# A change to a kernel

A Trainium2 kernel in Tile. Each change is traced through the code before it is run; then its result is given, and at the end why.

## The inputs

From the reference program:

~~~python
D_MODEL = 1024
BATCH = 1
SEQ = 2048
DEPTH = 2
N_A_LAYERS = DEPTH // 2
N_B_LAYERS = DEPTH - N_A_LAYERS
CHUNK = 128
A_EXPAND = 2
A_WIDTH = A_EXPAND * D_MODEL
A_GROUPS = 16
A_GROUP_DIM = A_WIDTH // A_GROUPS
HEAD_DIM = 64
N_Q_HEADS = D_MODEL // HEAD_DIM
N_KV_HEADS = max(1, N_Q_HEADS // 8)
Q_PER_KV = N_Q_HEADS // N_KV_HEADS
B_WIDTH = N_Q_HEADS * HEAD_DIM
KV_WIDTH = N_KV_HEADS * HEAD_DIM
WINDOW = 128
ROPE_THETA = 10000.0
EPS = 1e-5
kernel_name = "yoco_gmlp_swa_sink_hybrid"
_drawn_inputs = setup_inputs
def setup_inputs(seed: int = 0) -> dict:
    key = jax.random.key(seed)
    ks = jax.random.split(key, 20)
    f32 = jnp.float32
    nrm = lambda k, shp, sc: jax.random.normal(k, shp, f32) * sc
    return {
        "x": nrm(ks[0], (BATCH, SEQ, D_MODEL), 1.0),
        "a_norm_g": 1.0 + nrm(ks[1], (N_A_LAYERS, D_MODEL), 0.02),
        "a_w_in": nrm(ks[2], (N_A_LAYERS, D_MODEL, 3 * A_WIDTH), D_MODEL ** -0.5),
        "a_ln_g": 1.0 + nrm(ks[3], (N_A_LAYERS, A_WIDTH), 0.02),
        "a_ln_b": nrm(ks[4], (N_A_LAYERS, A_WIDTH), 0.02),
        "a_ws": nrm(ks[5], (N_A_LAYERS, A_GROUPS, CHUNK, CHUNK), 0.5 * CHUNK ** -0.5),
        "a_bs": 1.0 + nrm(ks[6], (N_A_LAYERS, A_GROUPS, CHUNK), 0.02),
        "a_w_out": nrm(ks[7], (N_A_LAYERS, A_WIDTH, D_MODEL), 0.5 * A_WIDTH ** -0.5),
        "kv_norm_g": 1.0 + nrm(ks[8], (D_MODEL,), 0.02),
        "w_kv": nrm(ks[9], (D_MODEL, 2 * KV_WIDTH), D_MODEL ** -0.5),
        "b_kv": nrm(ks[10], (2 * KV_WIDTH,), 0.02),
        "b_norm_g": 1.0 + nrm(ks[11], (N_B_LAYERS, D_MODEL), 0.02),
        "b_w_in": nrm(ks[12], (N_B_LAYERS, D_MODEL, 2 * B_WIDTH), D_MODEL ** -0.5),
        "b_bq": nrm(ks[13], (N_B_LAYERS, B_WIDTH), 0.02),
        "b_sinks": nrm(ks[14], (N_B_LAYERS, N_Q_HEADS), 1.0),
        "b_w_out": nrm(ks[15], (N_B_LAYERS, B_WIDTH, D_MODEL), B_WIDTH ** -0.5),
        "final_norm_g": 1.0 + nrm(ks[16], (D_MODEL,), 0.02),
    }
def setup_inputs(seed=0):
    import zlib
    import numpy as np
    out = dict(_drawn_inputs(seed))
    spreads = {}
    factors = {'a_norm_g': 5.861,
     'a_ln_g': 8.0,
     'a_ln_b': 8.0,
     'a_bs': 8.0,
     'kv_norm_g': 8.0,
     'b_kv': 4.956,
     'b_norm_g': 8.0,
     'b_bq': 8.0,
     'b_sinks': 64.0,
     'final_norm_g': 8.179}
    for name, (base, spread) in spreads.items():
        noise = np.random.default_rng([zlib.crc32(name.encode()), seed]).standard_normal(out[name].shape)
        drawn = base * np.exp(spread * noise) if base else spread * noise
        out[name] = __import__('jax').numpy.asarray(drawn.astype(out[name].dtype))
    for name, factor in factors.items():
        out[name] = (out[name] * factor).astype(out[name].dtype)
    return out
~~~

## The kernel

This version passes the check below. Parts that the changes do not touch are left out, as marked.

~~~python
import heapq
from collections import deque
from contextlib import ExitStack
import numpy as np
import concourse.bass as bass
import concourse.tile as tile
from concourse import mybir
from concourse._compat import with_exitstack
from concourse.masks import make_identity
F32 = mybir.dt.float32
F32R = mybir.dt.float32r
I32 = mybir.dt.int32
AF = mybir.ActivationFunctionType
ALU = mybir.AluOpType
P = 128
S = 2048
D = 1024
KD = D // P
TB = 512
NB = S // TB
TT = TB // P
AW = 2048
NJ = AW // P
NQ = 4
HD = 64
RING = 9
EPS = 1e-5
SC = HD ** -0.5
NEG = -3.0e38
TH = 2
# ... lines 31 to 37 stand in the diff
RN1 = 4
RN2 = 5
TAIL1 = 3
TAIL2 = 4
TAIL_POOL = ()
GATE_ENG = 'V'
STEPS = ("11", "12", "s2", "s1", "s3", "s4", "22")
PLAIN = ("11", "12", "21", "22")
# ... lines 46 to 56 stand in the diff
def trunk(ctx: ExitStack, tc: tile.TileContext, xT, wv, wug, wao, wkv, wqg, wbo, wbn, wsT, bs, gains, lngb,
          bq, bkv, sinks, rot, rotT, masks, out):
    nc = tc.nc
    V, A, G, PE = nc.vector, nc.scalar, nc.gpsimd, nc.tensor
    glob = ctx.enter_context(tc.tile_pool(name="glob", bufs=1))
    xcg = ctx.enter_context(tc.tile_pool(name="xcg", bufs=1))
    sm = ctx.enter_context(tc.tile_pool(name="sm", bufs=6))
    psum = ctx.enter_context(tc.tile_pool(name="psum", bufs=8, space=bass.MemoryType.PSUM))
    dram = ctx.enter_context(tc.tile_pool(name="dram", bufs=1, space=bass.MemoryType.DRAM))
    hD = [[dram.tile([P, TB], F32, name=f"h{b}_{k}", tag=f"h{b}_{k}") for k in range(KD)] for b in range(NB)]
    rD = [dram.tile([P, TB], F32, name=f"r{b}", tag=f"r{b}") for b in range(NB)]
    pD = [[dram.tile([P, TB], F32, name=f"p{b}_{k}", tag=f"p{b}_{k}") for k in range(KD)] for b in range(NB)]
    rxD = [dram.tile([P, TB], F32, name=f"rx{b}", tag=f"rx{b}") for b in range(NB)]
    vD = [[dram.tile([P, 2 * TT, 512], F32, name=f"v{i}_{c}", tag=f"v{i}_{c}") for c in range(4)] for i in range(2)]
    wscD = [dram.tile([P, 4, 2, P], F32, name=f"wsc{q}", tag=f"wsc{q}") for q in range(4)]
# ... lines 72 to 79 stand in the diff
        nc.sync.dma_start(dst, src)
    def slot(dt=F32):
        return gen[0].tile([P, TB], dt, name="s", tag="s")
    def bank():
        return psum.tile([P, 512], F32, name="ps", tag="ps")
    ident = glob.tile([P, P], F32, name="ident")
    make_identity(nc, ident)
    ident_r = glob.tile([P, P], F32R, name="ident_r")
# ... lines 88 to 99 left out
    A.activation(warm, neghalf, AF.Square)
# ... lines 101 to 103 left out
    def split(hi, lo, src, lo_eng=None):
        A.copy(hi, src)
        (lo_eng or V).tensor_tensor(lo, src, hi.bitcast(F32), ALU.subtract)
    def mm3(ps, ah, al, bh, bl, first, last):
        PE.matmul(ps, ah, bh, start=first, stop=False)
        PE.matmul(ps, ah, bl, start=False, stop=False)
        PE.matmul(ps, al, bh, start=False, stop=last)
    def mm3c(ps, ah, al, bh, bl, first):
        PE.matmul(ps, ah, bh, start=first, stop=False, skip_group_check=True)
        PE.matmul(ps, ah, bl, start=False, stop=False, skip_group_check=True)
        PE.matmul(ps, al, bh, start=False, stop=True, skip_group_check=True)
    now = [0]
    events = []
    def at(when, fn):
        heapq.heappush(events, (when, len(seq), fn))
        seq.append(0)
    seq = []
    def after(n, fn):
        at(now[0] + n, fn)
# ... lines 123 to 126 left out
    order = []
    for i in range(2):
        if i == 0:
            order += [wv[c // 2, 2 * (c % 2) + k // 4, k % 4] for c in range(4) for _ in range(2) for k in range(KD)]
        else:
            order += [wv[g, PLAIN.index(n), k] if n in PLAIN else sumD[2 * g + k // 2][int(n[1]) - 1][:, k % 2, :]
                      for g in range(2) for n in STEPS for k in range(4)]
        order += [(n, wug, j) for j0 in (0, 1, 2, 3, 8, 9, 10, 11) for n in STEPS for j in (j0, j0 + 4)]
        order += [(n, wao, j) for j0 in (0, 2, 4, 6) for n in STEPS for j in (j0, j0 + 1)]
    for b in range(NB):
# ... lines 137 to 143 stand in the diff
                order += wqgD[2 * i:2 * i + 2]
            elif kind == "g":
                order.append(wqgD[8 + 2 * i + j])
    order += [wbo[i] for i in range(8)]
    ready = deque()
    wraw = [None]
    pos = [0]
    wtag = [0]
    def fetch():
        if pos[0] >= len(order):
            return
        src = order[pos[0]]
        pos[0] += 1
        if isinstance(src, tuple) or src.shape[-1] == 512:
            ready.append(fetch_a(src))
            return
        w = xcg.tile([P, 2048], F32R, name="w", tag=("s2h", "s2l", "s1h", "s1l")[wtag[0] % 4])
        wtag[0] += 1
        wh, wl = w[:, :1024], w[:, 1024:]
        if src.shape[-1] == 2048:
            G.dma_start(w, src)
        else:
            for z in range(2):
                zs = slice(z * 512, (z + 1) * 512)
                raw = slot()
                load(raw, src[:, zs])
                split(wh[:, zs], wl[:, zs], raw)
        ready.append((wh, wl))
    units = {}
    def fetch_a(src):
        def rd(src):
            t = wraw[0].tile([P, 512], F32, name="w_raw", bufs=RAW_A)
            load(t, src)
# ... lines 177 to 190 left out
        if n == "12":
            u["12"] = rd(q[1])
            w = split_a(u["12"])
            G.tensor_tensor(u["22"], u["21"], u["22"], ALU.add)
            G.tensor_tensor(u["21"], u["11"], u["21"], ALU.subtract)
            G.tensor_tensor(u["11"], u["22"], u["11"], ALU.subtract)
            G.tensor_tensor(u["12"], u["12"], u["11"], ALU.subtract)
# ... lines 198 to 204 left out
    def weights():
        while len(ready) < LOOKAHEAD:
            if pos[0] >= len(order):
# ... lines 208 to 210 left out
    def sumsq_step(acc, src, eng=G):
        sq = slot()
        A.activation(sq, src, AF.Square)
        if acc is None:
            return sq
        eng.tensor_tensor(acc, acc, sq, ALU.add)
        return acc
    def by_token(mean, n):
        dg = slot()[:, :n * P].rearrange("p (c t) -> p c t", c=n)
        idb = ident[:, None, :].broadcast_to([P, n, P])
        V.tensor_tensor(dg, mean.rearrange("p (c t) -> p c t", c=n), idb, ALU.mult)
        m4 = sm.tile([P, n], F32, name="m4")
        V.tensor_reduce(m4, dg, mybir.AxisListType.X, ALU.add)
        V.tensor_scalar(m4, m4, EPS, None, ALU.add)
        r4 = sm.tile([P, n], F32, name="r4")
        G.tensor_tensor(r4, m4, neghalf.broadcast_to([P, n]), ALU.pow)
        return r4, dg, idb
    def rnorm(acc, done, wait=RN1, wait2=RN2, on_r4=None):
        ah, al = slot(F32R), slot(F32R)
        split(ah, al, acc, G)
        def first():
            ps = bank()
            PE.matmul(ps, inv_r, ah, start=True, stop=False)
            PE.matmul(ps, inv_r, al, start=False, stop=True)
            r4, _, idb = by_token(ps, TT)
# ... lines 236 to 254 left out
            after(wait2, second)
        after(wait, first)
    def proj(xh, xl):
        wh, wl = weights()
        ps = bank()
# ... lines 260 to 266 left out
    def hn_steps(b, hh, hl):
        box = []
# ... lines 269 to 288 left out
    with ExitStack() as actx:
# ... lines 290 to 298 left out
        def new_set(n):
            pool = xca if n in ("s3", "s4", "22") else xcg
            X[n] = [pool.tile([P, 4 * TB], F32R, name="x" + z, tag=n + z) for z in "hl"]
        def load_set(key, n):
            tiles = []
            for k in range(4):
                t = slot()
                load(t, setD[key][n][:, k])
                tiles.append(t)
            def second():
                new_set(n)
                for k in range(4):
                    ks = slice(k * TB, (k + 1) * TB)
                    split(X[n][0][:, ks], X[n][1][:, ks], tiles[k])
            after(1, second)
        def combos(q11, q12, q21, q22, key, k):
            put = lambda n, t: G.dma_start(setD[key][n][:, k], t)
            put("11", q11)
            put("12", q21)
            put("s4", q22)
            yield
            t1, t2 = slot(), slot()
            G.tensor_tensor(t1, q12, q11, ALU.subtract)
            put("s1", t1)
            G.tensor_tensor(t2, q22, t1, ALU.subtract)
            put("s2", t2)
            yield
            t3, t4 = slot(), slot()
            G.tensor_tensor(t3, q22, q12, ALU.subtract)
            put("s3", t3)
            G.tensor_tensor(t4, q21, t2, ALU.subtract)
            put("22", t4)
            yield
        def load_consts(q):
            w, c = slot(), slot()
            w3 = w.rearrange("p (j t) -> p j t", j=4)
            load(w3, wsT[:, 4 * q:4 * q + 4, :])
            load(c, bs[q * 512:(q + 1) * 512].partition_broadcast(P))
            def first():
                G.affine_select(out=w3, in_=w3, pattern=[[0, 4], [1, P]], base=0, channel_multiplier=-1,
                                compare_op=ALU.is_ge, fill=0.0)
            def second():
                ps = bank()
                PE.matmul(ps, ones, w, start=True, stop=True)
                for i in range(4):
                    ts, j = slice(i * P, (i + 1) * P), 4 * q + i
                    V.scalar_tensor_tensor(c[:, ts], ps[:, ts], ln_b[:, j:j + 1], c[:, ts], ALU.mult, ALU.add)
                for i, z in enumerate((w, c)):
                    G.dma_start(wscD[q][:, :, i, :], z.rearrange("p (j t) -> p j t", j=4))
            after(2, first)
            after(5, second)
        def stat_steps(b):
            acc = [None]
            tiles = {}
            def fetch_x(k):
                tiles[k] = slot()
                load(tiles[k], xT[b, k])
            def step(k):
                acc[0] = sumsq_step(acc[0], tiles.pop(k), V)
                if k == KD - 1:
                    rnorm(acc[0], lambda r: G.dma_start(rxD[b], r))
            return [lambda k=k: (k < KD and fetch_x(k), k > 1 and step(k - 2)) for k in range(KD + 2)]
        def x_steps(sb, k, tag):
            qs, its = [], []
            def begin():
                if sb == 0:
                    t = xcg.tile([P, 2048], F32, name="xq", tag=tag)
                    qs.extend(t[:, i * TB:(i + 1) * TB] for i in range(4))
                else:
                    qs.extend(slot() for _ in range(4))
                if sb:
                    for i, z in enumerate(qs):
                        load(z, xT[2 + i // 2, k + 4 * (i % 2)])
                    rs.extend(slot() for _ in range(2))
                    for h in range(2):
                        load(rs[h], rxD[2 + h])
                else:
                    rs.extend(r0[h] for h in range(2))
            rs = []
            def norm(i):
                h, n = i // 2, k + 4 * (i % 2)
                if sb:
# ... lines 381 to 387 stand in the diff
                norm(2 * h + 1)
            def step():
                if not its:
# ... lines 391 to 420 stand in the diff
            z = i % 2
# ... lines 422 to 430 stand in the diff
                def fourth():
                    for i, t in enumerate((hi.bitcast(F32), w)):
                        G.dma_start(dst[:, i * 1024 + z * 512:i * 1024 + (z + 1) * 512], t)
                after(1, fourth)
            after(6, third)
        def chain_of(width, product, keep, done, on_step):
            a = [bank() for _ in range(width)]
            product(a, "11", True)
            p1 = keep(a, 11)
            on_step(0)
            c = [bank() for _ in range(width)]
            product(c, "12", True)
            done(11, c, p1)
# ... lines 444 to 447 left out
            c = [bank() for _ in range(width)]
# ... lines 449 to 452 left out
            done(22, a, p5)
            on_step(4)
            product(c, "s4", False)
            done(12, c, u2)
            on_step(5)
            product(a, "22", False)
            done(21, a, None)
            on_step(6)
        def copies(banks, quarter):
            out = []
            for ps in banks:
                t = slot()
                A.copy(t, ps)
                out.append(t)
            return out
        def by_columns(banks, n, first):
            xh, xl = X[n]
            for ps in banks:
                wh, wl = weights()
                for k in range(4):
                    cs, ts = slice(k * P, (k + 1) * P), slice(k * TB, (k + 1) * TB)
                    mm3c(ps, wh[:, cs], wl[:, cs], xh[:, ts], xl[:, ts], first and k == 0)
                half()
        def by_tokens(banks, n, first):
            xh, xl = X[n]
            for k in range(4):
                wh, wl = weights()
                for t, ps in enumerate(banks):
                    ts = slice(k * TB + t * P, k * TB + (t + 1) * P)
                    mm3c(ps, xh[:, ts], xl[:, ts], wh, wl, first and k == 0)
                half()
        def vphase(sb):
            st = [sm.tile([P, 4, 6], F32, name="bst", bufs=16) for _ in range(2 * TT)]
            for g in range(2):
                def done(quarter, banks, old):
                    col, ch = 2 * g + quarter // 10 - 1, TT * (quarter % 10 - 1)
                    for t, ps in enumerate(banks):
                        if old:
                            v = old[t]
                            V.tensor_tensor(v, ps, v, ALU.add)
                        else:
                            v = slot()
                            A.copy(v, ps)
                        V.bn_stats(st[ch + t][:, col, :], v)
                        G.dma_start(vD[sb][col][:, ch + t, :], v)
                chain_of(TT, by_tokens, copies, done, lambda s: None)
            return moments(st)
        def vphase_first():
            st = [sm.tile([P, 4, 6], F32, name="bst", bufs=16) for _ in range(2 * TT)]
            for c in range(4):
                for h in range(2):
                    banks = [bank() for _ in range(TT)]
                    for k in range(KD):
                        wh, wl = weights()
                        for t, ps in enumerate(banks):
                            ts = slice(t * P, (t + 1) * P)
                            mm3(ps, fx[h, k][0][:, ts], fx[h, k][1][:, ts], wh, wl, k == 0, k == KD - 1)
                        half()
                    for t, ps in enumerate(banks):
                        v = slot()
                        A.activation(v, ps, AF.Copy, scale=r4[h][:, t:t + 1])
                        A.dma_start(vD[0][c][:, TT * h + t, :], v)
# ... lines 515 to 545 left out
        def ug_pair(sb, kh, jj, ln, pend, next_set, ahead):
            js = (8 * kh + jj, 8 * kh + jj + 4)
            us, sgs = [[None, None] for _ in js], [[None, None] for _ in js]
            vs = []
            def done(quarter, banks, old):
                h = quarter % 10 - 1
                for i, ps in enumerate(banks):
                    if quarter == 21:
                        t = slot()
                        A.activation(t, ps, AF.Silu)
                    else:
                        t = old[i]
                        V.tensor_tensor(t, ps, t, ALU.add)
                        if quarter == 22:
                            A.activation(t, t, AF.Silu)
                    (us if quarter < 20 else sgs)[i][h] = t
            def on_step(s):
                if pend:
                    gate(pend, ln, s)
                if s == 4:
                    vs.extend(load_v(sb, j) for j in js)
# ... lines 567 to 572 left out
            chain_of(2, by_columns, copies, done, on_step)
            return dict(js=js, us=us, sgs=sgs, vs=vs, key=(f"Y{kh}_", sb), jj=jj)
        def gate(pend, ln, s):
            if s < 2:
                mix(pend["js"][s], ln, *pend["vs"][s], pend["us"][s], pend["sgs"][s])
# ... lines 578 to 583 left out
        def res_loads(sb, kh, m, quarter):
            out = []
            for n in (2 * m, 2 * m + 1):
                b, n = 2 * sb + quarter % 10 - 1, n + 4 * (quarter // 10 - 1)
                t = slot()
                load(t, pD[b][n] if kh else xT[b, n])
                out.append(t)
            return out
        def out_pair(sb, kh, m, acc, next_set, pend, ln, res, ahead):
            ns = (2 * m, 2 * m + 1)
            def keep(banks, quarter):
                out = res.pop(quarter)
                for ps, t in zip(banks, out):
                    V.tensor_tensor(t, ps, t, ALU.add)
                return out
            def done(quarter, banks, old):
                if old is None:
                    old = keep(banks, quarter)
                else:
                    for ps, t in zip(banks, old):
                        V.tensor_tensor(t, ps, t, ALU.add)
                for i, t in enumerate(old):
                    b, n = 2 * sb + quarter % 10 - 1, ns[i] + 4 * (quarter // 10 - 1)
                    if kh == 0:
                        G.dma_start(pD[b][n], t)
                    else:
                        G.dma_start(hD[b][n], t)
                        acc[b % 2] = sumsq_step(acc[b % 2], t)
            def on_step(s):
                if pend:
                    gate(pend, ln, s)
                if s in (0, 1, 4):
                    q = {0: 12, 1: 22, 4: 21}[s]
                    res[q] = res_loads(sb, kh, m, q)
# ... lines 618 to 623 left out
            chain_of(2, by_columns, keep, done, on_step)
# ... lines 625 to 629 left out
        def first_x(h, k):
            t = slot()
            load(t, xT[h, k])
            return t
        def first_split(h, k, t):
            ks = slice((k % 4) * TB, (k % 4 + 1) * TB)
            hi, lo = (z[:, ks] for z in quarter[h, k // 4])
            A.activation(hi, t, AF.Copy, scale=a_g[:, k:k + 1])
            V.scalar_tensor_tensor(lo, t, a_g[:, k:k + 1], hi.bitcast(F32), ALU.mult, ALU.subtract)
            fx[h, k] = hi, lo
        box = [None, None]
        gl = [None]
        def in_turn(fn):
            if gl[0] is None:
                gl[0] = fn().ins
                return
# ... lines 646 to 657 stand in the diff
        for k in range(KD):
            xs.append(first_x(0, k))
            if k in FIRST_W:
                fetch()
            first_split(0, k, xs[k])
        load(lngb_sb, lngb)
        for k in range(KD):
            after(ST0 + k // 2, lambda k=k: first_stat(0, k, xs[k], 1))
        ys = []
        for k in range(KD):
# ... lines 668 to 677 stand in the diff
        for i, n in ((50, "11"), (53, "12"), (58, "s1"), (60, "s3"), (62, "s2")):
            after(i, lambda n=n: load_set(("X", 0), n))
        for sb in range(2):
            if sb:
                for i in range(36):
                    after(3 + 3 * i // 2, lambda i=i: prescale(i))
                ln = vphase(sb)
            else:
                ln = vphase_first()
                load_set(("X", 0), "s4")
# ... lines 688 to 697 stand in the diff
                for k in range(4):
                    for i, f in enumerate(x_steps(1, k, None)):
                        after(14 * (k + 3) + 5 + i, f)
            def ahead(kh, m, sb=sb, res=res):
                res[11] = res_loads(sb, kh, m, 11)
            for kh in range(2):
                for jj in range(4):
                    last = kh == 1 and jj == 3
                    pend = ug_pair(sb, kh, jj, ln, pend, ("Y0_", sb) if last else None, (lambda: ahead(0, 0)) if last else None)
            acc = [None, None]
            for kh in range(2):
                for m in range(2):
                    nxt = None
                    if m == 1:
                        nxt = ("Y1_", sb) if kh == 0 else ("X", 1) if sb == 0 else None
                    if sb and kh and m:
                        hn0 = ([], [])
                        for k, (f, g) in enumerate(zip(*hn_steps(0, *hn0))):
                            after(6 + k, f)
                            after(6 + k, g)
                    nx = 2 * kh + m + 1
                    out_pair(sb, kh, m, acc, nxt, pend, ln, res, (lambda: ahead(nx // 2, nx % 2)) if nx < 4 else None)
                    pend = None
            for h in range(2):
                rnorm(acc[h], lambda r, b=2 * sb + h: G.dma_start(rD[b], r))
    gen[0] = ctx.enter_context(tc.tile_pool(name="gen", bufs=GEN_B))
    bc = ctx.enter_context(tc.tile_pool(name="bc", bufs=1))
    qp = ctx.enter_context(tc.tile_pool(name="qp", bufs=5))
    msk = bc.tile([P, 3, P], F32, name="msk")
    nc.sync.dma_start(msk, masks)
    bq_sb = bc.tile([P, 2, KD], F32, name="bq_sb")
    nc.sync.dma_start(bq_sb, bq)
    bkv_sb = bc.tile([P, 256], F32, name="bkv_sb")
    nc.sync.dma_start(bkv_sb, bkv.partition_broadcast(P))
    sink_sb = bc.tile([P, 16], F32, name="sink_sb")
    nc.sync.dma_start(sink_sb, sinks.partition_broadcast(P))
# ... lines 734 to 739 stand in the diff
        sn = tab[:, 1, t0:t0 + nt, None, :].broadcast_to([P, nt, nh, HD])
        n = nt * nh * HD
        a, bb = slot()[:, :n], slot()[:, :n]
        av, bv = (z.rearrange("p (t h d) -> p t h d", t=nt, h=nh) for z in (a, bb))
        V.tensor_tensor(av, src, cs, ALU.mult)
        V.tensor_tensor(bv, src, sn, ALU.mult)
        a2, b2 = (z.rearrange("p (n f d) -> p n f d", f=2, d=32) for z in (a, bb))
        V.tensor_tensor(a2[:, :, 0, :], a2[:, :, 0, :], b2[:, :, 1, :], ALU.subtract)
        V.tensor_tensor(a2[:, :, 1, :], a2[:, :, 1, :], b2[:, :, 0, :], ALU.add)
        return a
    def natural(ps, t2, t, w2, hh, hl):
        for k in range(KD):
            wh, wl = w2[k // 4]
            ks = slice((k % 4) * 256, (k % 4 + 1) * 256)
            ts = slice(t * P, (t + 1) * P)
            mm3(ps[:, t2 * 256:(t2 + 1) * 256], hh[k][:, ts], hl[k][:, ts], wh[:, ks], wl[:, ks], k == 0, k == KD - 1)
        half()
    def kv_piece(b, tp, w2, hh, hl, tab):
        if not w2:
            w2.extend([weights(), weights()])
        ps = bank()
        for t2 in range(2):
            natural(ps, t2, 2 * tp + t2, w2, hh, hl)
        kvs = slot()
        kv3 = kvs.rearrange("p (t n) -> p t n", t=2)
        V.tensor_tensor(kv3, ps.rearrange("p (t n) -> p t n", t=2), bkv_sb[:, None, :].broadcast_to([P, 2, 256]),
                        ALU.add)
# ... lines 767 to 772 stand in the diff
            ks = slot(F32R).rearrange("p (h s r d) -> p h s r d", h=2, s=2, r=2)
            src = kr[:, t2, :, None, :].broadcast_to([P, 2, 2, HD])
            A.copy(ks[:, :, 0], src)
            V.tensor_tensor(ks[:, :, 1], src, ks[:, :, 0].bitcast(F32), ALU.subtract)
            kss.append(ks)
# ... lines 778 to 783 stand in the diff
                pst = bank().bitcast(F32R)
                for i in range(4):
                    PE.transpose(pst[:, i * P:(i + 1) * P], kss[t2][:, i // 2, i % 2].rearrange("p r d -> p (r d)"),
                                 ident_r)
                A.copy(kst[:, :, :, sl, :], pst.bitcast(F32).rearrange("p (h s k) -> p h s k", h=2, s=2))
        after(K_T, turn)
    def q_piece(j, hh, hl, qT, tabT):
        ps = proj(hh, hl)
        a, r = slot(), slot()
        for to in range(0, P, 32):
            fr = to ^ 32
            A.copy(r[to:to + 32], ps[fr:fr + 32])
        V.scalar_tensor_tensor(a, ps, bq_sb[:, 0, j:j + 1], tabT[0], ALU.add, ALU.mult)
        V.scalar_tensor_tensor(r, r, bq_sb[:, 1, j:j + 1], tabT[1], ALU.add, ALU.mult)
        V.tensor_tensor(a, a, r, ALU.add)
        for h in range(2):
            t = slot(F32R)
            s, o = slice(h * HD, (h + 1) * HD), slice((1 - h) * HD, (2 - h) * HD)
            A.copy(t[s], a[s])
            V.tensor_tensor(t[o], a[s], t[s].bitcast(F32), ALU.subtract)
            qT[2 * j + h] = t
    def g_piece(i, sg, hh, hl):
        A.copy(sg[:, i, :], proj(hh, hl))
    def scores(b, q, t, qT):
        c = b * TT + t
        cur, prv = c % RING, (c - 1) % RING
        ic = int(cur != 0)
        band = slice(0, RING, RING - 1) if cur == 0 else slice(prv, cur + 1)
        kv = q // 2
        mx = sm.tile([P, 4], F32, name="mx")
        den = sm.tile([P, 4], F32, name="den")
        pn = slot()
        pss = []
        for par in range(2):
            ps = bank()
            for i in range(2):
# ... lines 820 to 822 left out
                PE.matmul(o, lq, kst[:, kv, 0, band, :], start=True, stop=False)
                PE.matmul(o, lq, kst[:, kv, 1, band, :], start=False, stop=True)
            s4 = ps.rearrange("p (i a k) -> p i a k", i=2, a=2)
            own, sel = s4[:, :, ic, :], s4[:, :, 1 - ic, :]
            if c == 0:
                V.copy_predicated(sel, msk[:, 1, None, :].broadcast_to([P, 2, P]).bitcast(I32),
                                  msk[:, 2, None, :].broadcast_to([P, 2, P]))
            V.copy_predicated(sel, msk[:, 0, None, :].broadcast_to([P, 2, P]).bitcast(I32), own)
            V.tensor_reduce(mx[:, 2 * par:2 * par + 2], sel, mybir.AxisListType.X, ALU.max)
            pss.append(sel)
        sk = sink_sb[:, 4 * q:4 * q + 4]
        m = sm.tile([P, 4], F32, name="m")
        V.scalar_tensor_tensor(m, mx, SC, sk, ALU.mult, ALU.max)
        nm = sm.tile([P, 4], F32, name="nm")
        V.tensor_scalar(nm, m, -1.0, None, ALU.mult)
        es = sm.tile([P, 4], F32, name="es")
        V.tensor_tensor(es, sk, m, ALU.subtract)
        for i in range(4):
            A.activation(pn[:, i * P:(i + 1) * P], pss[i // 2][:, i % 2, :], AF.Exp, bias=nm[:, i:i + 1], scale=SC,
                         accum_out=den[:, i:i + 1])
        A.activation(es, es, AF.Exp)
        V.tensor_tensor(den, den, es, ALU.add)
        rd = sm.tile([P, 4], F32, name="rd")
# ... lines 846 to 875 stand in the diff
        A.copy(ov[64:128], pod[0:64])
        V.tensor_tensor(ov[0:64], pe[0:64], ov[0:64], ALU.add)
        V.tensor_tensor(ov[64:128], pod[64:128], ov[64:128], ALU.add)
    def gated(q, o, sg):
        A.activation(sg, sg, AF.Silu)
        YE = {'V': V, 'G': G}[GATE_ENG]
        YE.tensor_tensor(o, o, sg, ALU.mult)
    def split_y(q, o, yh, yl):
        for i in range(2):
            h, l = slot(F32R), slot(F32R)
            split(h, l, o[:, i, :])
            yh[2 * q + i], yl[2 * q + i] = h, l
    def out_pieces(b, yh, yl):
# ... lines 889 to 894 left out
        def piece(n):
            t = nxt.pop() if nxt else load_h(n)
            ps = proj(yh, yl)
            if n + 1 < KD:
                nxt.append(load_h(n + 1))
            V.tensor_tensor(t, ps, t, ALU.add)
            acc[0] = sumsq_step(acc[0], t, G)
            G.dma_start(fD[b][n], t)
            if n == KD - 1:
                rnorm(acc[0], done)
        def done(r):
            def first(n):
                t = slot()
                nc.sync.dma_start(t, fD[b][n])
                after(2, lambda: second(n, t))
            def second(n, t):
                V.scalar_tensor_tensor(t, t, f_g[:, n:n + 1], r, ALU.mult, ALU.mult)
                nc.sync.dma_start(out[n * P:(n + 1) * P, b * TB:(b + 1) * TB], t)
            for n in range(KD):
                after(1 + n, lambda n=n: first(n))
        return [lambda n=n: piece(n) for n in range(KD)]
    def outproj_b(b, yh, yl):
        hf, acc = [], [None]
        def finish(n, ps):
            t = slot()
            nc.sync.dma_start(t, hD[b][n])
            V.tensor_tensor(t, ps, t, ALU.add)
            hf.append(t)
            acc[0] = sumsq_step(acc[0], t, V)
            A.activation(t, t, AF.Copy, scale=f_g[:, n:n + 1])
        pss = [bank() for _ in range(4)]
        for u in range(4):
            wh, wl = weights()
            for n in range(4):
                for c2 in range(2):
                    c = 2 * u + c2
                    cs = slice(c2 * 512 + n * P, c2 * 512 + (n + 1) * P)
                    mm3(pss[n], wh[:, cs], wl[:, cs], yh[c], yl[c], c == 0, c == KD - 1)
# ... lines 933 to 936 left out
        ws = [weights() for _ in range(4)]
        for n in range(4, KD):
            t = slot()
            nc.sync.dma_start(t, hD[b][n])
            hf.append(t)
        def tail_norm(hs):
            box = []
            def first():
                ps = bank()
                PE.matmul(ps[:, :256], inv_d, acc[0][:, hs], start=True, stop=True)
                r4, dg, idb = by_token(ps[:, :256], 2)
                V.tensor_tensor(dg, idb, r4[:, :, None].broadcast_to([P, 2, P]), ALU.mult)
                box.append(dg)
            def second():
                ps = bank()
                PE.matmul(ps[:, :256], ones, box[0], start=True, stop=True)
                r = slot()[:, :256]
                A.copy(r, ps[:, :256])
                box.append(r)
            def third():
                r = box[1]
                for n in range(KD):
                    eng = G if n in TAIL_POOL else V
                    eng.tensor_tensor(hf[n][:, hs], hf[n][:, hs], r, ALU.mult)
                    nc.sync.dma_start(out[n * P:(n + 1) * P, b * TB + hs.start:b * TB + hs.stop], hf[n][:, hs])
            return first, second, third
        for th in range(2):
            hs = slice(th * 256, (th + 1) * 256)
            for n in range(4, KD):
                wh, wl = ws[n - 4]
                ps = bank()[:, :256]
                for c in range(KD):
                    cs = slice(c * P, (c + 1) * P)
                    mm3(ps, wh[:, cs], wl[:, cs], yh[c][:, hs], yl[c][:, hs], c == 0, c == KD - 1)
                half()
                t = hf[n][:, hs]
                V.tensor_tensor(t, ps, t, ALU.add)
                sq = slot()[:, :256]
                A.activation(sq, t, AF.Square)
                V.tensor_tensor(acc[0][:, hs], acc[0][:, hs], sq, ALU.add)
                A.activation(t, t, AF.Copy, scale=f_g[:, n:n + 1])
            first, second, third = tail_norm(hs)
            if th == 0:
                after(TAIL1, first)
                after(TAIL2, second)
# ... lines 982 to 987 left out
    for b in range(NB):
        tab = slot().rearrange("p (a t d) -> p a t d", a=2, t=TT)
        nc.sync.dma_start(tab, rot[b])
        tabT = [slot(), slot()]
        for i in range(2):
            nc.sync.dma_start(tabT[i], rotT[b, i])
        hh, hl = hn0
        qT, yh, yl = {}, {}, {}
        os_, sgs = {}, {}
# ... lines 997 to 1008 stand in the diff
                os_[q] = qp.tile([P, 2, TB], F32, name="o")
            sp, halves = scores(b, q, t, qT)
            def second():
                pT = turn_p(sp)
                def third():
                    values(q, t, pT, halves, os_[q])
                    if t == TT - 1:
# ... lines 1016 to 1021 stand in the diff
            hn0 = ([], [])
            for k, (f, g) in enumerate(zip(*hn_steps(b + 1, *hn0))):
                at(h0 + HN0[b > 0] + k, f)
                at(h0 + (36 if b == 0 else 46 + 3 * k / 8), g)
        for p in PIECES2 if b else PIECES:
            kind, i, j = p[0], int(p[1]), int(p[2])
            if kind == "k":
# ... lines 1029 to 1036 stand in the diff
                q_piece(2 * i + j, hh, hl, qT, tabT)
            else:
                if j == 0:
                    sgs[i] = qp.tile([P, 2, TB], F32, name="sg", bufs=3)
# ... lines 1041 to 1047 stand in the diff
def _layout(i):
    f = lambda n: np.asarray(i[n], np.float32) if np.asarray(i[n]).dtype == np.float32 else np.asarray(i[n])
    c = np.ascontiguousarray
    x = f("x")[0]
    w_in, w_out = f("a_w_in")[0], f("a_w_out")[0]
    bw_in, bw_out = f("b_w_in")[0], f("b_w_out")[0]
    w_kv = f("w_kv")
    a = {}
    a["xT"] = c(x.reshape(NB, TB, KD, P).transpose(0, 2, 3, 1))
    wv = w_in[:, AW:2 * AW].reshape(2, 4, P, 2, 2, 512)
    a["wv"] = c(wv.transpose(3, 4, 0, 1, 2, 5)).reshape(2, 4, 4, P, 512)
# ... lines 1059 to 1069 left out
    a["wbn"] = c(bw_out.reshape(KD, P, KD, P).transpose(2, 1, 0, 3)).reshape(8, P, 1024)
# ... lines 1071 to 1079 left out
    inv = np.power(np.float32(10000.0), -np.arange(0, HD, 2, dtype=np.float32) / np.float32(HD)).astype(np.float32)
# ... lines 1081 to 1083 left out
    ct = cs.reshape(NB, TB, 2, HD).transpose(0, 2, 3, 1).copy()
    ct[:, 1, :HD // 2] *= -1
    a["rotT"] = c(np.concatenate([ct, ct], axis=2))
    a["rot"] = c(cs.reshape(NB, TT, P, 2, HD).transpose(0, 2, 3, 1, 4))
# ... lines 1088 to 1091 left out
_INS = ["xT", "wv", "wug", "wao", "wkv", "wqg", "wbo", "wbn", "wsT", "bs", "gains", "lngb", "bq", "bkv", "sinks",
        "rot", "rotT", "masks"]
def build(arrays):
    import concourse.bacc as _bacc
    nc = _bacc.Bacc("TRN2", target_bir_lowering=False, num_devices=1)
    args = [nc.dram_tensor(f"in_{n}", arrays[n].shape, F32, kind="ExternalInput").ap() for n in _INS]
    args.append(nc.dram_tensor("out_T", (D, S), F32, kind="ExternalOutput").ap())
# ... lines 1099 to 1107 left out
~~~

## The check

Each version is built for the chip and then run in the instruction-level simulator with its race detector on. The run must end, and the outputs must be finite and agree with the reference within bounds. A version can fail by a data race, a semaphore race, a deadlock, NaN or inf, wrong values, a read of memory that it has not written, or a refusal by the build. The simulator fills memory that was never written with NaN and refuses most reads of bytes that still belong to an earlier tile. Tile gives a tile its slot at its first write; tiles of one tag take their slots in the order in which the code first writes them, while other ready work may be reordered; a deadlock over slots is found when the kernel is built.

## Change 1, to the kernel above

~~~diff
--- before.py
+++ after.py
@@ -31,7 +31,7 @@
 W_BUFS = 4
 LOOKAHEAD = 3
 GEN_A = 18
-GEN_B = 37
+GEN_B = 33
 RAW_A = 12
 ST0 = 1
 FIRST_W = (0, 2, 5)
@@ -46,11 +46,13 @@
 PIECES = "k00 k01 q00 q01 g00 q10 q11 g01 q20 q21 g10 q30 q31 g11 g20 g21 g30 g31".split()
 PIECES2 = ("k00 k01 q00 q01 g00 g01 q10 q11 g10 g11 o00 o01 o02 o03 o04 q20 q21 g20 g21 q30 q31 g30 g31 "
            "o05 o06 o07").split()
-ATT0 = [11 + 2.3 * i for i in range(16)]
+ATT0 = [11 + 2.1 * i for i in range(16)]
 ATT1 = [13 + 3 * i for i in range(8)] + [37 + 2.8 * i for i in range(8)]
 ATT3 = [12 + 2.6 * i for i in range(8)] + [36 + 1.6 * i for i in range(4)] + [44.5 + 1.6 * i for i in range(4)]
+SUMS = (37, 41, 55, 58, 69, 72, 83, 86)
+Y_S = (11, 13, 15, 16)
 S_T = 4
-T_PV = 3
+T_PV = 4
 K_T = 5
 HN0 = (26, 40)
 @with_exitstack
@@ -72,8 +74,8 @@
     sumD = [[dram.tile([P, 2, 512], F32, name=f"su{i}_{n}", tag=f"su{i}_{n}") for n in range(4)] for i in range(4)]
     setD = {(s, i): {n: dram.tile([P, 4, TB], F32, name=f"{s}{i}_{n}", tag=f"{s}{i}_{n}") for n in STEPS}
             for s in ("X", "Y0_", "Y1_") for i in range(2)}
-    wbD = [dram.tile([P, 2048], F32, name=f"wb{i}", tag=f"wb{i}") for i in range(26)]
-    wkvD, wqgD, wboD = wbD[:2], wbD[2:18], wbD[18:]
+    wbD = [dram.tile([P, 2048], F32, name=f"wb{i}", tag=f"wb{i}") for i in range(18)]
+    wkvD, wqgD = wbD[:2], wbD[2:]
     fD = [[dram.tile([P, TB], F32, name=f"f{b}_{k}", tag=f"f{b}_{k}") for k in range(KD)] for b in range(NB)]
     gen = [None]
     def load(dst, src):
@@ -137,7 +139,7 @@
         for p in PIECES2 if b else PIECES:
             kind, i, j = p[0], int(p[1]), int(p[2])
             if kind == "o":
-                order.append(wboD[j])
+                order.append(wbn[j])
             elif kind == "k" and j == 0:
                 order += wkvD
             elif kind == "q" and j == 0:
@@ -381,7 +383,7 @@
                     V.scalar_tensor_tensor(qs[i], qs[i], a_g[:, n:n + 1], rs[h], ALU.mult, ALU.mult)
                 else:
                     hi, lo = fx[h, n]
-                    in_turn(lambda: G.tensor_tensor(qs[i], hi.bitcast(F32), lo.bitcast(F32), ALU.add))
+                    V.tensor_tensor(qs[i], hi.bitcast(F32), lo.bitcast(F32), ALU.add)
                     V.tensor_tensor(qs[i], qs[i], rs[h], ALU.mult)
             def norms(h):
                 norm(2 * h)
@@ -391,30 +393,21 @@
                     its.append(combos(qs[0], qs[2], qs[1], qs[3], ("X", sb), k))
                 next(its[0])
             return [begin, lambda: None, lambda: None, lambda: norms(0), lambda: norms(1), step, step, step]
-        def sum_job(i):
-            t = [xcg.tile([P, 2048], F32, name="qa", tag=tag) for tag in ("11h", "11l")]
-            a11, a12, a21, a22 = (t[z // 2][:, (z % 2) * 1024:(z % 2 + 1) * 1024] for z in range(4))
+        def sum_job(i, u):
+            a11, a12, a21, a22 = (slot() for _ in range(4))
             for t, q in ((a21, 2), (a22, 3), (a11, 0), (a12, 1)):
-                load(t.rearrange("p (u c) -> p u c", u=2),
-                     wv[i // 2, q, 2 * (i % 2):2 * (i % 2) + 2].rearrange("u p c -> p u c"))
-            after(2, lambda: quarter_sums(a11, a12, a21, a22, lambda n, t: G.dma_start(
-                sumD[i][n], t.rearrange("p (u c) -> p u c", u=2))))
-        def quarter_sums(a11, a12, a21, a22, put):
-            def tt(out, a, b, op):
-                for z in range(2):
-                    zs = slice(z * 512, (z + 1) * 512)
-                    in_turn(lambda: G.tensor_tensor(out[:, zs], a[:, zs], b[:, zs], op))
-            tt(a22, a21, a22, ALU.add)
-            put(0, a22)
-            tt(a21, a11, a21, ALU.subtract)
-            put(2, a21)
-            tt(a11, a22, a11, ALU.subtract)
-            put(1, a11)
-            tt(a12, a12, a11, ALU.subtract)
-            put(3, a12)
+                load(t, wv[i // 2, q, 2 * (i % 2) + u])
+            def tt(n, out, a, b, op):
+                G.tensor_tensor(out, a, b, op)
+                G.dma_start(sumD[i][n][:, u, :], out)
+            def sums():
+                tt(0, a22, a21, a22, ALU.add)
+                tt(2, a21, a11, a21, ALU.subtract)
+                tt(1, a11, a22, a11, ALU.subtract)
+                tt(3, a12, a12, a11, ALU.subtract)
+            after(3, sums)
         pre_jobs = [(wkv[i], wkvD[i], kv_g[:, 4 * i:4 * i + 4], 4) for i in range(2)]
         pre_jobs += [(wqg[i], wqgD[i], b_g, 8) for i in range(16)]
-        pre_jobs += [(wbn[i], wboD[i], None, 8) for i in range(8)]
         def prescale(i):
             src, dst, g, nk = pre_jobs[i // 2]
             nk //= 2
@@ -422,9 +415,8 @@
             w = slot()
             load(w, src[:, z * 512:(z + 1) * 512])
             w3 = w.rearrange("p (k n) -> p k n", k=nk)
-            if g is not None:
-                gb = g[:, z * nk:(z + 1) * nk, None].broadcast_to([P, nk, 512 // nk])
-                after(4, lambda: G.tensor_tensor(w3, w3, gb, ALU.mult))
+            gb = g[:, z * nk:(z + 1) * nk, None].broadcast_to([P, nk, 512 // nk])
+            after(4, lambda: G.tensor_tensor(w3, w3, gb, ALU.mult))
             def third():
                 hi = slot(F32R)
                 split(hi, w.bitcast(F32R), w)
@@ -646,12 +638,7 @@
             with tc.issue_after(gl[0]):
                 gl[0] = fn().ins
         def first_stat(h, k, t, wait):
-            if h and box[1]:
-                sq = slot()
-                A.activation(sq, t, AF.Square)
-                in_turn(lambda: G.tensor_tensor(box[1], box[1], sq, ALU.add))
-            else:
-                box[h] = sumsq_step(box[h], t, V)
+            box[h] = sumsq_step(box[h], t, V)
             if k == KD - 1:
                 rnorm(box[h], lambda r: r0.update({h: r}), wait, 4, lambda z: r4.update({h: z}))
         xs = []
@@ -668,10 +655,8 @@
             after(1 + k // 2, lambda k=k: ys.append(first_x(1, k)))
             after(3 + k // 2, lambda k=k: first_split(1, k, ys[k]))
             after(6 + k // 2, lambda k=k: first_stat(1, k, ys[k], 2))
-        for i in range(4):
-            after(14 + 9 * i, lambda i=i: sum_job(i))
         for k in range(4):
-            for i, f in enumerate(x_steps(0, k, ("12h", "12l")[k % 2])):
+            for i, f in enumerate(x_steps(0, k, ("12h", "12l", "s2h", "s2l")[k])):
                 after(17 + 8 * k + i, f)
         for q in range(4):
             after(14 + 4 * q, lambda q=q: load_consts(q))
@@ -688,10 +673,9 @@
                 load_set(("X", 0), "22")
             pend = None
             res = {}
-            if sb:
-                for i in range(16):
-                    after(114 + 3 * i, lambda i=i: prescale(36 + i))
             if sb == 0:
+                for i in range(8):
+                    after(SUMS[i], lambda i=i: sum_job(i // 2, i % 2))
                 for b in range(2, 4):
                     for i, f in enumerate(stat_steps(b)):
                         after(3 + 16 * (b - 2) + 3 * i // 2, f)
@@ -734,6 +718,9 @@
     kst = bc.tile([P, 2, 2, RING, P], F32R, name="kst")
     vst = bc.tile([P, RING, 2, 2, HD], F32R, name="vst")
     V.memset(kst[:, :, :, RING - 1, :].bitcast(F32), 0.0)
+    vdt = bc.tile([P, RING - 1, 2, 2, HD], F32R, name="vdt")
+    vl = bc.tile([P, P], F32, name="vl")
+    V.memset(vl, 0.0)
     V.memset(vst[:, RING - 1].bitcast(F32), 0.0)
     def rope(src, nh, t0, nt, tab):
         cs = tab[:, 0, t0:t0 + nt, None, :].broadcast_to([P, nt, nh, HD])
@@ -767,6 +754,10 @@
         c0 = b * TT + 2 * tp
         kr = rope(kv3[:, :, 0:P].rearrange("p t (h d) -> p t h d", h=2), 2, 2 * tp, 2, tab)
         kr = kr.rearrange("p (t h d) -> p t h d", t=2, h=2)
+        vd = slot()[:, :256].rearrange("p (t n) -> p t n", t=2)
+        V.tensor_tensor(vd[:, 0], kv3[:, 0, P:2 * P], vl, ALU.subtract)
+        V.tensor_tensor(vd[:, 1], kv3[:, 1, P:2 * P], kv3[:, 0, P:2 * P], ALU.subtract)
+        A.copy(vl, kv3[:, 1, P:2 * P])
         kss = []
         for t2 in range(2):
             sl = (c0 + t2) % RING
@@ -778,6 +769,9 @@
             vsrc = kv3[:, t2, P:2 * P].rearrange("p (h d) -> p h d", h=2)
             A.copy(vst[:, sl, :, 0, :], vsrc)
             V.tensor_tensor(vst[:, sl, :, 1, :], vsrc, vst[:, sl, :, 0, :].bitcast(F32), ALU.subtract)
+            dsrc = vd[:, t2].rearrange("p (h d) -> p h d", h=2)
+            A.copy(vdt[:, (c0 + t2) % (RING - 1), :, 0, :], dsrc)
+            V.tensor_tensor(vdt[:, (c0 + t2) % (RING - 1), :, 1, :], dsrc, vdt[:, (c0 + t2) % (RING - 1), :, 0, :].bitcast(F32), ALU.subtract)
         def turn():
             for t2 in range(2):
                 sl = (c0 + t2) % RING
@@ -846,30 +840,32 @@
         V.reciprocal(rd, den)
         p4 = pn.rearrange("p (h k) -> p h k", h=4)
         G.tensor_tensor(p4, p4, rd[:, :, None].broadcast_to([P, 4, P]), ALU.mult)
-        return pn, (cur, prv)
+        return pn, (c % (RING - 1), prv)
     def turn_p(pn):
         ps = bank()
         for i in range(4):
             PE.transpose(ps[:, i * P:(i + 1) * P], pn[:, i * P:(i + 1) * P], ident)
-        h_, l_ = slot(), slot()
-        A.activation(h_.bitcast(F32R), ps, AF.Copy)
-        V.tensor_tensor(l_, ps, h_, ALU.subtract)
-        pT = []
-        for sign, base in ((1, 0), (-1, -1)):
-            for x in (h_, l_):
-                y = slot(F32R)
-                G.affine_select(out=y.rearrange("p (h q) -> p h q", h=4), in_=x.rearrange("p (h q) -> p h q", h=4),
-                                pattern=[[0, 4], [sign, P]], base=base, channel_multiplier=-sign,
-                                compare_op=ALU.is_ge, fill=0.0)
-                pT.append(y)
+        h_, l_ = slot(F32R), slot(F32R)
+        A.activation(h_, ps, AF.Copy)
+        V.tensor_tensor(l_, ps, h_.bitcast(F32), ALU.subtract)
+        pT = [h_, l_]
+        for x in (h_, l_):
+            y = slot(F32R)
+            G.affine_select(out=y.rearrange("p (h q) -> p h q", h=4),
+                            in_=x.bitcast(F32).rearrange("p (h q) -> p h q", h=4), pattern=[[0, 4], [1, P]], base=0,
+                            channel_multiplier=-1, compare_op=ALU.is_ge, fill=0.0)
+            pT.append(y)
         return [pT[:2], pT[2:]]
     def values(q, t, pT, halves, o):
         kv = q // 2
+        dif, prv = halves
         po = bank()
-        for ck in range(2):
-            w = vst[:, halves[ck], kv].rearrange("p r d -> p (r d)")
-            for i, x in enumerate(pT[ck]):
-                PE.matmul(po, w, x, start=ck + i == 0, stop=ck + i == 2)
+        n = 0
+        for v, pair in ((vst[:, prv, kv], pT[0]), (vdt[:, dif, kv], pT[1])):
+            w = v.rearrange("p r d -> p (r d)")
+            for x in pair:
+                PE.matmul(po, w, x, start=n == 0, stop=n == 3)
+                n += 1
         ov = o[:, :, t * P:(t + 1) * P]
         pe, pod = (po[:, i * 256:(i + 1) * 256].rearrange("p (i q) -> p i q", i=2) for i in range(2))
         A.copy(ov[0:64], pe[64:128])
@@ -997,12 +993,19 @@
         kvw = []
         h0 = now[0]
         halves_done = [0] * NQ
-        def finish_quad(q, done=halves_done, os_=os_, sgs=sgs, yh=yh, yl=yl, last_block=b + 1 == NB):
+        asked = [0] * NQ
+        def to_split(q, asked=asked, os_=os_, yh=yh, yl=yl):
+            asked[q] += 1
+            if asked[q] == 2:
+                split_y(q, os_[q], yh, yl)
+        def finish_quad(q, to_split=to_split, done=halves_done, os_=os_, sgs=sgs, yh=yh, yl=yl, last_block=b + 1 == NB):
             done[q] += 1
             if done[q] == 2:
                 gated(q, os_[q], sgs[q])
                 if last_block:
                     split_y(q, os_[q], yh, yl)
+                else:
+                    to_split(q)
         def attend(i, b=b, qT=qT, os_=os_, finish_quad=finish_quad):
             q, t = divmod(i, TT)
             if t == 0:
@@ -1016,6 +1019,9 @@
                         finish_quad(q)
                 after(T_PV, third)
             after(S_T, second)
+        if b:
+            for q in range(NQ):
+                at(h0 + Y_S[q], fin[q])
         for i in range(16):
             at(h0 + (ATT0, ATT1, ATT1, ATT3)[b][i], lambda i=i, f=attend: f(i))
         if b + 1 < NB:
@@ -1029,8 +1035,6 @@
                 kv_piece(b, j, kvw, hh, hl, tab)
             elif kind == "o":
                 if j == 0:
-                    for q in range(NQ):
-                        split_y(q, prev[q], *ys)
                     outs = out_pieces(b - 1, *ys)
                 outs[j]()
             elif kind == "q":
@@ -1041,7 +1045,8 @@
                 g_piece(j, sgs[i], hh, hl)
                 if j == 1:
                     finish_quad(i)
-        prev, ys = os_, (yh, yl)
+        ys = yh, yl
+        fin = [lambda q=q, to_split=to_split: to_split(q) for q in range(NQ)]
     outproj_b(NB - 1, yh, yl)
     while events:
         half()
~~~

### Trace

1. Hunks in order.
 - GEN_B goes 37 to 33; ATT0, T_PV (3 to 4), SUMS and Y_S alter trace times.
 - wbD shrinks to 18; "o" weights come from `wbn[j]`.
 - The x norm add becomes a V op. `sum_job` uses four slots per half job. Prescale loses its wbn jobs.
 - `first_stat` always uses `sumsq_step`. `x_steps` tags become 12h, 12l, s2h, s2l.
 - The sum jobs move behind the first v phase.
 - `vdt` and `vl` are added. `values` uses V_prev plus masked P times a difference.
 - `split_y` of earlier blocks is spread over `to_split` and `fin`.

2. Algebra of `values`. Column k of pn belongs to the current chunk for k<=q, else to the previous one. The old sum was mask·P·Vcur + (1-mask)·P·Vprv. The new one is P·Vprv + mask·P·(Vcur-Vprv), which is equal. The select keeps q-k>=0 (`pattern=[[0, 4], [1, P]]`, `channel_multiplier=-1`), as the old first pair did. `pT[:2]` are the unmasked pair against vst, `pT[2:]` the masked pair against vdt. Start is at n=0 and stop at n=3, one group over a whole bank, so first_mm clears only its own bank.

3. vdt contents. For b=0, tp=0: vd[0]=V0-vl with vl memset to zero; vd[1]=V1-V0; then vl=V1. tp=1: V2-V1, V3-V2, vl=V3. Block 1 starts with V4-V3, and the last pair gives V15-V14. The V read of vl precedes the A overwrite in the code, so Tile orders that WAR pair. For c=0, prv=8, and vst slot 8 is memset to zero; P there is zero where k>q and the full product is zero. V0-0 supplies the value. No unwritten byte is read.

4. Ring reuse. vdt slot c%8 is overwritten by c+8, that is by the k pieces of block b+2. How late are block b's `values` traced? A half is 12 matmuls of 512 columns in `by_columns`, and `natural` has 24 of 256 per half. A proj of 24 by 512 should then count two halves, though its half calls are left out. Block 0 has 4+32=36 halves, the later ones 52. Block 0's last attend, at 42.5, fires at 43, second at 47, third at 51: half 15 of block 1. Block 1's last fires at 57, with third at 65: half 13 of block 2. Both precede the overwrite in block b+2. vst[4b-1] is replaced by 4b+8, also in block b+2. The rings hold.

5. Is y complete before `o00`? That piece starts at half 4+16=20. `fin[q]` fires at 11, 13, 15, 16, and the finish side ends by 15. `asked[q]==2` is reached by 16 for all quads. The defaults bind each block's own `asked`, `os_`, `yh`, and `fin` is read at `at(...)` before it is rebound. The last block splits directly in `finish_quad`, once. No missing key in yh.

6. Slots with GEN_B=33. At half 20 of block 1 the trace order holds y 16, tabT 2, qT 8, pn(19) 1, pT(13) 4, and pT(16) 4 more: 35. Is this a deadlock? The four pT(13) tiles are released by the PE matmuls of `values`, which write a bank and need no slot. These are ready and may be scheduled ahead. Likewise qT is released by score matmuls, and pn by transposes. So the 35 is not a cycle by itself; what binds is tiles whose release itself needs a later slot.

7. The binding set in block 3 near half 49: previous y 16, current y of quads 0, 1, 2 is 12, acc 1, and a loaded h tile if it sits in a slot, 30 in all. A pT group needs h_, l_ and one y at once, 33. The matmul on h_ then frees its tile for the second y. The previous y is released by o05 to o07 matmuls, which write only banks, though their weights pass through `raw` slots first. It is close, but no cycle appears on the printed lines. In `outproj_b` there are y 16, hf 8, acc and temporaries, below 33.

8. Space. Four slots fewer free 8192 bytes. vdt takes 8·2·2·64·4=8192 and vl 512. The growth is 512 bytes; the total cannot be formed from the printed lines.

9. Weights for "o". `wbn` is (8,P,1024), so `fetch` takes the raw path: two loads, split into wh and wl. That matches the hi/lo content formerly put into wboD with g None. The order length is unchanged. Prescale now covers 18 jobs, 36 calls, matching `range(36)`, so `g` is never None.

10. Sums. a22=a21+a22, a21=a11-a21, a11=a22-a11, a12=a12-a11, stored to n=0, 2, 1, 3 as before. `sumD[i][n][:, u, :]` from wv[i//2,q,2(i%2)+u] matches the reader's `sumD[2 * g + k // 2]...[:, k % 2, :]`. The last trace time is 86+3=89, inside the 112 halves of the ug pairs, before vphase(1) fetches. The four slots are released by G and DMA only.

11. xq in tags s2h and s2l. k=2 starts at 33, k=3 at 41 and ends at 48; `load_set` of "s2" comes at 62. Does `quarter` occupy s2 before? Its allocation is left out. If it did, xq would wait for matmuls near half 60 whose banks are emptied through later slots, a cycle. The printed lines do not show it. Five set pairs (s1, s2, s3, s4, 22) exist beyond 11 and 12 and four are needed, so s2 can be free.

12. Operand rules. affine_select reads and writes SBUF only. `V.tensor_tensor(l_, ps, ...)` has one PSUM input. The V add in `norm` takes two SBUF inputs from partition 0, the same quadrant. h_ and l_ are rounded F32R tiles fed to PE, as wanted.

13. Weighing. Arithmetic, indices and ordering close. The remaining risk is a slot deadlock, from 33 slots or the s2 tags. The riskiest new access is the read of `vdt[:, dif, kv]`, closed by the write at `(c0 + t2) % (RING - 1)`. The forecast is a pass, with deadlock as the alternative.

Verdict before the run: it passes the check (chance of passing: 71 in 100).

### Result

The version passed the check. It also gave the right result on a Trainium2 chip.

## Why change 1 passed

A near version read memory that it had not written, or went out of bounds:

~~~text
RuntimeError: Attempt to read data for sbuf tensor o_14013 (id: 2153) accessed memory that's potentially conflicting with
  - wa_12335 (line 181, id: 1896)
~~~

From that version to this one:

~~~diff
--- before.py
+++ after.py
@@ -47,5 +47,5 @@
 PIECES2 = ("k00 k01 q00 q01 g00 g01 q10 q11 g10 g11 o00 o01 o02 o03 o04 q20 q21 g20 g21 q30 q31 g30 g31 "
            "o05 o06 o07").split()
-ATT0 = [11 + 2.3 * i for i in range(16)]
+ATT0 = [11 + 2.1 * i for i in range(16)]
 ATT1 = [13 + 3 * i for i in range(8)] + [37 + 2.8 * i for i in range(8)]
 ATT3 = [12 + 2.6 * i for i in range(8)] + [36 + 1.6 * i for i in range(4)] + [44.5 + 1.6 * i for i in range(4)]
@@ -994,5 +994,10 @@
         h0 = now[0]
         halves_done = [0] * NQ
-        def finish_quad(q, done=halves_done, os_=os_, sgs=sgs, yh=yh, yl=yl, last_block=b + 1 == NB):
+        asked = [0] * NQ
+        def to_split(q, asked=asked, os_=os_, yh=yh, yl=yl):
+            asked[q] += 1
+            if asked[q] == 2:
+                split_y(q, os_[q], yh, yl)
+        def finish_quad(q, to_split=to_split, done=halves_done, os_=os_, sgs=sgs, yh=yh, yl=yl, last_block=b + 1 == NB):
             done[q] += 1
             if done[q] == 2:
@@ -1000,4 +1005,6 @@
                 if last_block:
                     split_y(q, os_[q], yh, yl)
+                else:
+                    to_split(q)
         def attend(i, b=b, qT=qT, os_=os_, finish_quad=finish_quad):
             q, t = divmod(i, TT)
@@ -1015,5 +1022,5 @@
         if b:
             for q in range(NQ):
-                at(h0 + Y_S[q], lambda q=q, prev=prev, ys=ys: split_y(q, prev[q], *ys))
+                at(h0 + Y_S[q], fin[q])
         for i in range(16):
             at(h0 + (ATT0, ATT1, ATT1, ATT3)[b][i], lambda i=i, f=attend: f(i))
@@ -1039,5 +1046,6 @@
                 if j == 1:
                     finish_quad(i)
-        prev, ys = os_, (yh, yl)
+        ys = yh, yl
+        fin = [lambda q=q, to_split=to_split: to_split(q) for q in range(NQ)]
     outproj_b(NB - 1, yh, yl)
     while events:
~~~

The easiest break is `split_y` reading `o` before its last quarter is written. In the near version, block 0's last attend is due at 11 + 2.3·15 = 45.5. It fires at 46, `second` at 50 and `third`, with `values`, at 54. Counting two halves per `proj` (its lines are left out), block 0 has 36 halves, so that is half 18 of block 1. `split_y(q, prev[q], *ys)` for quad 3 was traced at `Y_S[3]` = 16. It read all of `o` while at least the t=3 columns, and the gate, were still to come. Tile follows code order, so no dependency on those later writes exists. The bytes still belonged to an earlier tile, as the message says: `o_14013` against `wa_12335`. The message does not name the quad; quad 3 of block 0 is the likely one.

This version has two guards. `asked[q] == 2` lets `split_y` be traced only after both the timed call and `finish_quad` have asked. The 2.1 step puts the last attend at 42.5, hence 43, 47, 51: half 15, before 16. Either alone should cure this read (not run separately). The rule, a read sees only writes traced before it, comes from the code order and the message. The result also came out right on a chip.

The trace in hindsight. Step 5 decided it: it puts `asked[q]==2` and "the finish side ends by 15" against 16 and 20, and both recount correctly. Only step 7's tally is false: "30 in all" leaves out quad 3's four qT tiles, still to be read by the attend that fires at half 50, so its own list comes to 34 before the pT group. The build's success settles the slot doubts of steps 6, 7 and 11 and the space doubt of step 8. Step 4's two halves per `proj` and step 11's "s2 can be free" rested on left-out lines.

To carry over. When a read of a tile is moved to its own trace time, work out the trace time of the tile's last write in every block, including delays carried into the next block, or find the counter that makes the read come second.
